# A change to a kernel

A Trainium2 kernel in raw Bass. Each change is traced through the code before it is run; then its result is given, and at the end why.

## The inputs

From the reference program:

~~~python
D_MODEL = 1024
BATCH = 1
SEQ = 512
DEPTH = 2
DEC_BATCH = 8
DEC_SEQ = 8
PAST_LEN = 1024
PAGE_SIZE = 128
N_A_LAYERS = (DEPTH + 1) // 2
N_C_LAYERS = DEPTH // 2
MIX_WIDTH = D_MODEL
S5_WIDTH = MIX_WIDTH // 2
S5_GROUP = 16
S5_GROUPS = S5_WIDTH // S5_GROUP
S5_STATE = 64
S5_DT_MIN = 0.001
S5_DT_MAX = 0.1
MOBA_HEADS = 8
MOBA_HEAD_DIM = (MIX_WIDTH - S5_WIDTH) // MOBA_HEADS
MOBA_BLOCK = 256
MOBA_TOPK = 3
MOBA_QCHUNK = 16
ROPE_THETA = 500000.0
ROPE_DIM = MOBA_HEAD_DIM // 4
HGRN_WIDTH = MIX_WIDTH // 2
HGRN_HEADS = 4
HGRN_HEAD_DIM = HGRN_WIDTH // HGRN_HEADS
HGRN_CHUNK = 64
SB_HEADS = 8
SB_HEAD_DIM = (MIX_WIDTH - HGRN_WIDTH) // SB_HEADS
SB_QBLOCK = 128
IN_A = S5_WIDTH + 3 * MOBA_HEADS * MOBA_HEAD_DIM
IN_C = 4 * HGRN_WIDTH + 3 * SB_HEADS * SB_HEAD_DIM
D_FF = 2816
CONV_W = 3
PLE_DIM = 256
POOL_NUM = 5
POOL_DEN = 4
EPS = 1e-6
NEG = -1e30
kernel_name = 'hybrid_s5_moba_hgrn2_stickbreak_step'
~~~

The reference program's inputs, by name, type and shape:

~~~text
x_prompt: float32 [1, 512, 1024]
x_sample: float32 [8, 8, 1024]
p_prompt: float32 [2, 1, 512, 256]
p_sample: float32 [2, 8, 8, 256]
cache_moba_k: float32 [1, 80, 128, 8, 64]
cache_moba_v: float32 [1, 80, 128, 8, 64]
state_s5_re: float32 [1, 8, 32, 64]
state_s5_im: float32 [1, 8, 32, 64]
state_hgrn: float32 [1, 8, 4, 128, 128]
cache_sb_k: float32 [1, 80, 128, 8, 64]
cache_sb_v: float32 [1, 80, 128, 8, 64]
state_ffn: float32 [2, 8, 2, 5632]
page_table: int32 [8, 8]
g_mix_pre: float32 [2, 1024]
g_mix_post: float32 [2, 1024]
g_ffn_pre: float32 [2, 1024]
g_ffn_post: float32 [2, 1024]
w_ffn_up: float32 [2, 1024, 5632]
w_ffn_conv: float32 [2, 3, 5632]
b_ffn_conv: float32 [2, 5632]
w_ffn_down: float32 [2, 2816, 1024]
w_ple_proj: float32 [2, 256, 1024]
w_ple_gate: float32 [2, 1024, 1024]
g_ple: float32 [2, 1024]
w_in_a: float32 [1, 1024, 2048]
w_out_a: float32 [1, 1024, 1024]
s5_a_re: float32 [1, 32, 64]
s5_a_im: float32 [1, 32, 64]
s5_log_dt: float32 [1, 32]
s5_b_re: float32 [1, 32, 64, 16]
s5_b_im: float32 [1, 32, 64, 16]
s5_c_re: float32 [1, 32, 16, 64]
s5_c_im: float32 [1, 32, 16, 64]
s5_d: float32 [1, 32, 16]
s5_w_glu: float32 [1, 512, 512]
s5_b_glu: float32 [1, 512]
w_in_c: float32 [1, 1024, 3584]
w_out_c: float32 [1, 1024, 1024]
hgrn_lb: float32 [2, 512]
g_hgrn_norm: float32 [1, 128]
~~~

## The kernel

This version passes the check below. Parts that the changes do not touch are left out, as marked.

~~~python
from contextlib import ExitStack
import concourse.bass as bass
import numpy as np
from concourse import mybir
F32 = mybir.dt.float32
F32R = mybir.dt.float32r
I32 = mybir.dt.int32
ALU = mybir.AluOpType
ACT = mybir.ActivationFunctionType
AXX = mybir.AxisListType.X
P = 128
D = 1024
KD = D // P
TP = 512
NB = 8
TS = 8
NS = NB * TS
T = TP + NS
HALF = T // 2
# ... lines 20 to 36 left out
HH = 4
CL = 128
NCL = TP // CL
LEVELS = [64, 32, 16, 8, 4, 2, 1]
# ... lines 41 to 57 left out
CON = {"ident": 0, "ones": P, "rot": 2 * P, "tri": 3 * P}
# ... lines 59 to 62 left out
def build(nc, A):
    with ExitStack() as ctx:
        def sb(name, cols, dt=F32, parts=P):
            return ctx.enter_context(nc.sbuf_tensor("sb_" + name, [parts, cols], dt))
        def sem(name):
            return ctx.enter_context(nc.semaphore(name))
# ... lines 69 to 88 left out
        psum = ctx.enter_context(nc.psum_tensor("psum", [P, 8, 512], F32))
# ... lines 90 to 104 left out
        ident, ones, rot, tri = (con[:, CON[x]:CON[x] + P] for x in ("ident", "ones", "rot", "tri"))
# ... lines 106 to 116 left out
        pe_stage, act_stage, dve_stage = sem("pe_stage"), sem("act_stage"), sem("dve_stage")
        x_in = [sem(f"x_in{k}") for k in range(KD)]
        con_in, vec_in, lcon_in, pages_in = (sem(x) for x in ("con_in", "vec_in", "lcon_in", "pages_in"))
        slab_in = [sem(f"slab_in{i}") for i in range(RING)]
        acc_ready = sem("acc_ready")
        raw_in = [sem(f"raw_in{i}") for i in range(RAW)]
        draw_in = [sem(f"draw_in{i}") for i in range(DRING)]
        wh_ready, wl_ready, xh_ready, xl_ready, part_done, h_new = (
            sem(x) for x in ("wh_ready", "wl_ready", "xh_ready", "xl_ready", "part_done", "h_new"))
        dve_step, act_step, pool_step = sem("dve_step"), sem("act_step"), sem("pool_step")
        sq_ready, rs_ready, sq_sum = sem("sq_ready"), sem("rs_ready"), sem("sq_sum")
        part_sq, part_sum, prod_ready, late_norm = sem("part_sq"), sem("part_sum"), sem("prod_ready"), sem("late_norm")
        stored = sem("stored")
# ... lines 130 to 132 left out
            def do(self, ins):
                self.n += 1
                ins.then_inc(self.s, 1)
                self.eng.wait_ge(self.s, self.base + self.n)
# ... lines 137 to 206 left out
        copied = {"act": sem("act_copied"), "dve": sem("dve_copied")}
# ... lines 208 to 239 left out
        class Loader:
# ... lines 241 to 267 left out
            def free(self, at, n, then):
                held = [u for u in self.until[at:at + n] if u is not None]
                for s in (acc_ready, wl_ready):
                    need = [v for t, v in held if t is s]
                    if need:
                        self.sp.wait_ge(s, max(need))
# ... lines 274 to 278 left out
        def act_split_rhs(e, src, high, after=None):
# ... lines 280 to 418 left out
        def dve_update(e, layer, gain, half, arrive=None, rs=True):
# ... lines 420 to 440 left out
        def act_split_half(e, src, high, half, after=None, ks=range(KD)):
# ... lines 442 to 447 left out
        def dve_split_half(e, src, high, low, half, ks=range(KD)):
# ... lines 449 to 453 left out
        def mm_half(e, out, w, x, half, x_parts=None, ks=range(KD)):
# ... lines 455 to 472 left out
        def pe_sweeps(e, acc, pairs, x, buf, pre):
# ... lines 474 to 476 left out
            for j in range(4):
                pe_sweep_unit(e, t[f"B{j}"], pairs, x, j, 1)
                if j == 0:
                    wait_emptied(e, t["nA"])
                    parts = [z[:, i * HALF:(i + 1) * HALF] for z in (buf[0][2], buf[0][1]) for i in range(2)]
                    pe_sums(e, psum[:, 2 * t["nA"].s, 0:HALF], parts, 4, 2).then_inc(acc_ready, 1)
                if j == 2 and pre:
                    wait_emptied(e, t["pA"])
                    pe_squares(e, psum[:, 2 * t["pA"].s, 0:HALF], 0, range(KD)).then_inc(acc_ready, 1)
        def pe_late_sums(e, t, buf):
            wait_emptied(e, t)
            parts = [z[:, i * HALF:(i + 1) * HALF] for z in (buf[1][2], buf[1][1]) for i in range(2)]
            pe_sums(e, psum[:, 2 * t.s, 0:HALF], parts, 4, 2).then_inc(acc_ready, 1)
# ... lines 490 to 502 left out
        s5_in, bc_in, params_ready, turn_ready = sem("s5_in"), sem("bc_in"), sem("params_ready"), sem("turn_ready")
# ... lines 504 to 614 left out
        u_norm = sem("u_norm")
# ... lines 616 to 645 left out
        def pe_rope(e, acc):
            done = [None] * 8
            for m in range(9):
# ... lines 649 to 655 left out
                if m >= 1:
# ... lines 657 to 659 left out
                    for half in range(2):
                        last = e.eng.matmul(pair(t.s)[:, half, :], rot, zqk[:, m - 1, half * HALF:(half + 1) * HALF],
# ... lines 662 to 773 left out
        def sp_proj_a(ld, n):
# ... lines 775 to 777 left out
            for dst, name in S5_LOADS[3:]:
                ld.sp.dma_start(dst, A[name]).then_inc(bc_in, 16)
            for j in range(4):
                ld.load(4 + j, n + 17)
            ld.sp.dma_start(lcon[:, :], A["lcon"][0]).then_inc(lcon_in, 16)
            ld.sp.dma_start(pages[0:1, :], A["pages"]).then_inc(pages_in, 16)
# ... lines 784 to 790 left out
        kp_full, mt_zero = sem("kp_full"), sem("mt_zero")
        tables_ready, hin_ready, roped = sem("tables_ready"), sem("hin_ready"), sem("roped")
        mt_in = [sem("mt_in0"), sem("mt_in1")]
# ... lines 794 to 937 left out
        def sp_s5_kernels(ld):
            ld.sp.wait_ge(mt_zero, 1)
            for j in range(4):
                ld.sp.wait_ge(kp_full, j + 1)
                for s in range(CH):
                    ld.sp.dma_start(mt[SC * s:SC * s + SC, 8 * j:8 * j + 8, SC * s:P], kp[j % 2][:, :, 0:P - SC * s])\
# ... lines 944 to 1052 left out
        kv_in = [sem(f"kv_in{i}") for i in range(4)]
        queries, k_used, v_used, z_copied, bias_ready, sw_ready, wt_full, wt_ready, rden_ready, o_scaled, ot_full, y_copied = (
            sem(x) for x in ("queries", "k_used", "v_used", "z_copied", "bias_ready", "sw_ready", "wt_full", "wt_ready",
                             "rden_ready", "o_scaled", "ot_full", "y_copied"))
        neg_ready, soft_ready, sub_ready = sem("neg_ready"), sem("soft_ready"), sem("sub_ready")
        def sp_stream(eng, keys, values, layer, gates):
            def pair_of(i, n):
                ids = [[eng.value_load(pages[0:1, bass.ds((2 * i + s) * NPG + g, 1)], min_val=0,
                                       max_val=keys.shape[0] - 1) for g in range(NPG)] for s in range(2)]
                for cache, at, used in ((keys, 0, k_used), (values, 2, v_used)):
                    for s in range(2):
                        dst = kv[at + s]
                        if isinstance(i, int):
                            if at + s in gates:
                                gates[at + s]()
                            if layer == 0 and at + s == 2:
                                dst = h_values
                        if n is not None:
                            eng.wait_ge(used, n + s)
                        for g in range(NPG):
                            src = cache[bass.ds(ids[s][g], 1)]
                            src = src.rearrange("a p n -> p (a n)") if len(cache.shape) == 3 else \
                                src.rearrange("a p c n -> p (a c n)")
                            eng.dma_start(dst[:, g, :], src).then_inc(kv_in[at + s], 16)
            pair_of(0, NB * layer - 1 if layer else None)
            with eng.Fori(1, NPAIR) as i:
                pair_of(i, NB * layer - 1 + 2 * i)
# ... lines 1080 to 1130 left out
        def dve_queries(e):
            v = e.eng
            e.st.do(v.memset(qz_flat, 0.0))
            q = zqk[:, 0:4, TP:T].rearrange("p c (i s t) -> p c i s t", s=2, t=TS)
            for s in range(2):
                for g in range(2):
                    at = 16 * s + 8 * g
                    e.st.do(v.tensor_copy(qz[64 * g:64 * g + 64, :, :, s, at:at + TS], q[64 * g:64 * g + 64, :, :, s, :]))
# ... lines 1139 to 1147 left out
        def dve_outputs(e, i, n, rden):
# ... lines 1149 to 1160 left out
            for s in range(2):
                for g in range(2):
                    at = TP + (2 * i + s) * TS
                    o = s_out[64 * g:64 * g + 64, s * P:(s + 1) * P].rearrange("p (c x) -> p c x", c=4)
                    last = v.tensor_copy(y[64 * g:64 * g + 64, 4:8, at:at + TS], o[:, :, 16 * s + 8 * g:16 * s + 8 * g + TS])
# ... lines 1166 to 1170 left out
        sco_ready, nmx_ready, prob_ready, pn_ready, ptr_ready, pt_ready, o_unit, o_copied = (
            sem(x) for x in ("sco_ready", "nmx_ready", "prob_ready", "pn_ready", "ptr_ready", "pt_ready", "o_unit", "o_copied"))
# ... lines 1173 to 1214 left out
        def act_moba_prompt(e):
# ... lines 1216 to 1219 left out
            act.wait_ge(stored, 16 * 5)
# ... lines 1221 to 1247 left out
        def dve_moba_prompt(e):
            v, do = e.eng, e.st.do
            v.wait_ge(stored, 16 * 5)
# ... lines 1251 to 1320 left out
        TU = 2 + TP + NB * (2 + TS)
# ... lines 1322 to 1329 left out
        fst_in, pt_in, pw_in = sem("fst_in"), sem("pt_in"), sem("pw_in")
        conv_a, conv_d, geg_ready, x_new = sem("conv_a"), sem("conv_d"), sem("geg_ready"), sem("x_new")
# ... lines 1332 to 1347 left out
        def sp_dense(ld, slot0, slabs_n, at, per=1):
# ... lines 1349 to 1423 left out
        def act_up(e, acc):
# ... lines 1425 to 1438 left out
            def pairs_of(i, count):
                for j in range(count):
                    for v in range(2):
# ... lines 1442 to 1448 left out
                        act.activation(u[:, 2:2 + HALF], psum[:, 2 * s, 0:HALF], ACT.Copy)
                        act.activation(u[:, 2 + HALF:2 + TP], psum[:, 2 * s + 1, 0:TP - HALF], ACT.Copy)
                        act.activation(u[:, 2 + TP:TU].rearrange("p (b t) -> p b t", b=NB)[:, :, 2:],
                                       psum[:, 2 * s + 1, TP - HALF:HALF].rearrange("p (b t) -> p b t", b=NB), ACT.Copy)\
# ... lines 1453 to 1462 left out
            pairs_of(0, 4)
            with act.Fori(1, ROUNDS) as i:
                pairs_of(i, 4)
            high_parts(0, 3)
            pairs_of(ROUNDS, REST)
            e.mark()
            act_split_down(e, 1, (acc_ready, n0 + 2 * FT))
            high_parts(12, 15)
            act.wait_ge(geg_ready, g0 + FT)
            high_parts(15, 20)
            act.wait_ge(stored, 16 * (6 if e.downs == 0 else 12))
            high_parts(20, FT)
            e.parts += FT
            e.raws = [x + 2 * FT // RAW for x in raws]
            acc.skip(2 * FT)
            e.ups += 1
        def dve_up(e, acc, layer):
            v = e.eng
            c0 = acc.count["act"]
            g0 = e.ups * FT
# ... lines 1483 to 1492 left out
            def pairs_of(i, count):
                for j in range(count):
                    for w in range(2):
# ... lines 1496 to 1507 left out
                        e.st.do(v.tensor_scalar(cs_, us[:, :, 0:TS], tap[0], tap[3], ALU.mult, ALU.add))
                        v.scalar_tensor_tensor(cv[:, 0:TP], u[:, 1:1 + TP], tap[1], cv[:, 0:TP], ALU.mult, ALU.add)
                        e.st.do(v.scalar_tensor_tensor(cs_, us[:, :, 1:1 + TS], tap[1], cs_, ALU.mult, ALU.add))
                        v.scalar_tensor_tensor(cv[:, 0:TP], u[:, 2:2 + TP], tap[2], cv[:, 0:TP], ALU.mult, ALU.add)
                        last = v.scalar_tensor_tensor(cs_, us[:, :, 2:2 + TS], tap[2], cs_, ALU.mult, ALU.add)
# ... lines 1513 to 1518 left out
                        e.st.do(v.tensor_copy(o[:, 2:18].rearrange("p (b j) -> p b j", j=2), us[:, :, TS:TS + 2]))
# ... lines 1520 to 1545 left out
        def sp_up(ld, n0):
            sp = ld.sp
# ... lines 1548 to 1551 left out
            with sp.Fori(1, ROUNDS) as i:
                for j in range(RING):
                    sp.wait_ge(wl_ready, w0 + j + 1 - RAW + i * RING)
                    sp.dma_start(slabs[:, j % RAW], A["w8"][bass.ds(row + j + i * RING, 1)]
# ... lines 1556 to 1587 left out
        def act_split_down(e, n, used=None):
            slot = n % DRING
            e.eng.wait_ge(draw_in[slot], 16 * (e.downs * ((2 * KD + DRING - 1 - slot) // DRING) + n // DRING + 1))
# ... lines 1591 to 1593 left out
        def act_down(e, acc, buf):
            for m in range(KD):
                t = acc.next("act")
                if m < KD - 1:
                    act_split_down(e, 2 * m + 2, (part_done, KD * e.downs + m + 1))
# ... lines 1599 to 1604 left out
            e.downs += 1
# ... lines 1606 to 1628 left out
        def pe_layer_end(e, acc, layer):
# ... lines 1630 to 1636 left out
            for m in range(KD):
                wait_emptied(e, t[f"p{m}"])
                mm_tile(e, pair(t[f"p{m}"].s), plew[:, m // 4, 2 * (m % 4):2 * (m % 4) + 2], ptile, 2).then_inc(acc_ready, 1)
                if m == 0:
                    wait_emptied(e, t["n"])
                    z = pair(t["n"].s)
                    pe_sums(e, z[:, 0, :], [b[:, 0:HALF] for b in (down_sums[2], down_sums[1])], KD, KD - 2)
                    pe_sums(e, z[:, 1, :], [b[:, HALF:T] for b in (down_sums[2], down_sums[1])], 0, 0).then_inc(acc_ready, 1)
            pe_sweeps(e, acc, gate_pairs, (hh_, hl_), gate_sums, layer + 1 < DEPTH)
            e.layer += 1
        def act_sweep_out(e, t, j, half):
            wait_filled(e, t)
            src = psum[:, 2 * t.s:2 * t.s + 2, 0:HALF]
# ... lines 1650 to 1654 left out
        def act_sweep_gate(e, t, j, half):
            wait_filled(e, t)
            e.eng.activation(a[:, 2 * j:2 * j + 2, COLS[half]], psum[:, 2 * t.s:2 * t.s + 2, 0:HALF], ACT.Sigmoid)\
# ... lines 1658 to 1844 left out
        def sp_layer_end(ld, at, up_stage, pre):
# ... lines 1846 to 1852 left out
            for s in (pe_stage, act_stage, dve_stage):
                ld.sp.wait_ge(s, up_stage)
            plew_row = ld.row + KD
            for j in range(2):
                ld.sp.dma_start(plew[:, j], A["w8"][plew_row + j].rearrange("p (k n) -> p k n", k=KD)).then_inc(pw_in, 16)
# ... lines 1858 to 1870 left out
        def heads(at, n=T):
            return cut(at, HH * n).rearrange("p (h t) -> p h t", h=HH)
        qh, kh, bh, gh = (heads(take(HH * T)) for _ in range(4))
# ... lines 1874 to 1876 left out
        ex = heads(take(HH * T))
        ke = heads(take(HH * T))
        att_at = take(HH * NCL * P)
        att = cut(att_at, HH * NCL * P).rearrange("p (u t) -> p u t", t=CL)
        att_s = cut(take(HH * NS), HH * NS).rearrange("p (h t) -> p h t", h=HH)
        kt_at = take(2048)
        qe = heads(kt_at, HALF)
        kt = cut(kt_at, 2048).rearrange("p (u d) -> p u d", d=P)
        assert scratch <= WX and _c[0] <= 27952, _c[0]
        s0 = a_sb[:, 0:NB * HH * P].rearrange("p (b h v) -> p b h v", b=NB, h=HH)
        sp_state = a_sb[:, NB * HH * P:(NB + 1) * HH * P].rearrange("p (h v) -> p h v", h=HH)
        kt_s = rstd[0:NS, 0:HH * P].rearrange("p (h d) -> p h d", h=HH)
        vx = y_sb[0:NS, 0:HH * NB * P].rearrange("p (h b v) -> p h b v", h=HH, b=NB)
# ... lines 1890 to 1905 left out
        def pe_proj_c(e, acc):
# ... lines 1907 to 1913 left out
            pe_squares(e, psum[:, 2 * t["p"].s, 0:HALF], 1, range(KD)).then_inc(acc_ready, 1)
# ... lines 1915 to 1958 left out
        def act_proj_c(e, acc):
# ... lines 1960 to 1987 left out
            for m in range(12):
# ... lines 1989 to 1993 left out
                if m == 7:
                    for n, g in enumerate(GROUPS):
                        e.eng.wait_ge(b_ready, 2 * n + 2)
                        e.eng.activation(bh[:, g, :], bh[:, g, :], ACT.Ln).then_inc(lf_ready, 1)
        def dve_proj_c(e, acc):
# ... lines 1999 to 2026 left out
            for m in range(8):
# ... lines 2028 to 2033 left out
                do(v.tensor_scalar(bh[:, i, :], kh[:, i, :], oml[:, i:i + 1], lb[:, i:i + 1], ALU.mult, ALU.add))
                v.tensor_scalar(kh[:, i, :], bh[:, i, :], -1.0, 1.0, ALU.mult, ALU.add).then_inc(b_ready, 1)
# ... lines 2036 to 2041 left out
                ld.load(j, n + 9)
            for j in range(4):
                ld.load(4 + j, n + 12)
            ld.splits += 8
            sp_split_first(ld)
            sp_dense_split(ld, 20, n + 32)
# ... lines 2048 to 2055 stand in the diff
            pe = e.eng
            for held in used:
                pe.wait_ge(*held)
            pe.wait_ge(b_ready, HH)
            for u in range(16):
                hh, c = divmod(u, NCL)
                last = pe.matmul(psum[:, 4 + u // 4, (u % 4) * P:(u % 4 + 1) * P], kh[:, hh, c * CL:(c + 1) * CL],
                                 qh[:, hh, c * CL:(c + 1) * CL], start=True, stop=True)
            last.then_inc(dg_ready, 1)
            def level(i):
                w = LEVELS[i]
                for g in range(2):
                    pe.wait_ge(qk_ready, 2 * i + g + 1)
                    for u in range(8):
                        hh, c = 2 * g + u // NCL, u % NCL
                        last = pe.matmul(psum[:, 4 + g, u * 64:(u + 1) * 64], ke[:, hh, c * CL:(c + 1) * CL],
                                         qe[:, hh, c * 64:(c + 1) * 64], start=True, stop=True)
                    if w <= TS // 2:
# ... lines 2074 to 2076 left out
                    if i == 0 and g == 1:
                        for hh in range(HH):
# ... lines 2079 to 2081 left out
            for i in range(len(LEVELS)):
# ... lines 2083 to 2086 left out
        def pe_hgrn(e, acc):
            pe = e.eng
            pe.wait_ge(copied["act"], acc.count["act"])
            for g in range(2):
                pe.wait_ge(kk_ready, g + 1)
                for u in range(8 * g, 8 * g + 8):
                    hh, c = divmod(u, NCL)
                    pe.transpose(psum[:, u // 4, (u % 4) * P:(u % 4 + 1) * P], ke[:, hh, c * CL:(c + 1) * CL], ident)
# ... lines 2095 to 2097 left out
            def states(c):
                for hh in range(HH):
                    last = pe.matmul(psum[:, 5 + c % 2, hh * P:(hh + 1) * P], kt[:, NCL * hh + c, :],
                                     vh[:, c, hh * P:(hh + 1) * P], start=True, stop=True)
                last.then_inc(st_mm, 1)
            def out_of(hh, c):
                return psum[:, hh, c * CL:(c + 1) * CL]
            pe.wait_ge(ktc_ready, 2)
            states(0)
            for hh in range(HH):
                for c in range(NCL):
                    pe.matmul(out_of(hh, c), vh[:, c, hh * P:(hh + 1) * P], att[:, NCL * hh + c, :], start=(c == 0),
                              stop=(c == 0), skip_group_check=True)
            pe.wait_ge(ktc_ready, 3)
            for hh in range(HH):
                pe.matmul(psum[:, 4, hh * NS:(hh + 1) * NS], vhs[0:NS, hh * P:(hh + 1) * P], att_s[0:NS, hh, :],
# ... lines 2114 to 2119 stand in the diff
                        pe.wait_ge(st_new, c)
                    states(c + 1)
                if c:
                    pe.wait_ge(st_new, c)
                    for hh in range(HH):
# ... lines 2125 to 2157 stand in the diff
            act.preload_act_table_set("natural_log_exp_and_others")
            n0 = acc.n
            def level(i):
                for n, g in enumerate(GROUPS):
                    act.wait_ge(ex_ready, 2 * i + n + 1)
                    x = ex[:, g, :] if LEVELS[i] <= TS // 2 else ex[:, g, 0:TP]
                    act.activation(x, x, ACT.Exp).then_inc(exa_ready, 1)
            level(0)
            for j in range(8):
# ... lines 2167 to 2169 left out
                if j + 1 < len(LEVELS):
                    level(j + 1)
                if j == 6:
                    for n, g in enumerate(GROUPS):
                        act.wait_ge(ex_ready, 2 * len(LEVELS) + n + 1)
                        act.activation(ke[:, g, :], ke[:, g, :], ACT.Exp).then_inc(exa_ready, 1)
            e.mark()
        def act_hgrn(e):
            act = e.eng
            act.activation(ex, bh, ACT.Exp).then_inc(exb_ready, 1)
            for n in range(2):
                act.wait_ge(kt_ready, n + 1)
# ... lines 2182 to 2188 stand in the diff
                               ACT.Copy).then_inc(oc_ready, 1)
            for n, g in enumerate(GROUPS):
                act.wait_ge(oc_ready, n + 1)
# ... lines 2192 to 2199 stand in the diff
            v, do = e.eng, e.st.do
            tt = v.tensor_tensor
            L = LCON[1]
            for hh in range(HH):
                v.wait_ge(lf_ready, hh // 2 + 1)
                do(v.tensor_tensor_scan(out=bh[:, hh, :], data0=lcon[:, L["reset"]:L["reset"] + T], data1=bh[:, hh, :],
                                        initial=0.0, op0=ALU.mult, op1=ALU.add))
            v.wait_ge(acc_ready, n0 + 2)
            do(v.memset(ke, 0.0))
            def add_diagonal(g):
                v.wait_ge(dg_ready, 1)
                do(tt(att[:, 8 * g:8 * g + 8, :], psum[:, 4 + 2 * g:6 + 2 * g, :].rearrange("p b (u t) -> p (b u) t", t=CL),
                      ident.unsqueeze(1).to_broadcast([P, 8, CL]), ALU.mult))
            def add_level(i, g):
                w = LEVELS[i]
# ... lines 2215 to 2220 left out
                if i == 0 and g == 1:
                    do(tt(att_s[0:NS], psum[0:NS, 6, 0:HH * NS].rearrange("p (h t) -> p h t", h=HH),
                          ident[0:NS, 0:NS].unsqueeze(1).to_broadcast([NS, HH, NS]), ALU.mult))
                if w <= TS // 2:
                    do(v.copy_predicated(
                        att_s[0:NS, GROUPS[g], :].rearrange("p h (n x) -> p h n x", x=2 * w)[:, :, :, w:],
                        mask[0:NS, 0:32].rearrange("p (n x) -> p n x", x=w).unsqueeze(1).to_broadcast([NS, 2, 32 // w, w]),
                        psum[0:NS, 6 + g, 64 * g:64 * g + 64].rearrange("p (h n x) -> p h n x", h=2, x=w)))
            def columns(i):
                return T if LEVELS[i] <= TS // 2 else TP
            def blocks(z, i, g):
                return z[:, GROUPS[g], 0:columns(i)].rearrange("p h (n x) -> p h n x", x=2 * LEVELS[i])
            def differences(i):
                w = LEVELS[i]
                for g in range(2):
                    bb, xx = blocks(bh, i, g), blocks(ex, i, g)
# ... lines 2237 to 2242 left out
            for i, w in enumerate(LEVELS):
                for g in range(2):
# ... lines 2245 to 2248 left out
                    xx = blocks(ex, i, g)
                    v.wait_ge(exa_ready, 2 * i + g + 1)
                    do(tt(qe[:, GROUPS[g], 0:columns(i) // 2].rearrange("p h (n x) -> p h n x", x=w),
# ... lines 2252 to 2255 left out
                if i + 1 < len(LEVELS):
# ... lines 2257 to 2260 left out
            for g, hs in enumerate(GROUPS):
                add_level(len(LEVELS) - 1, g)
                for z, n, at in ((bh[:, hs, 0:TP], CL, 0), (bh[:, hs, TP:T], TS, TP)):
# ... lines 2264 to 2267 left out
                last.then_inc(ex_ready, 1)
            for g, hs in enumerate(GROUPS):
                v.wait_ge(exa_ready, 2 * len(LEVELS) + g + 1)
                tt(ke[:, hs, :], ke[:, hs, :], kh[:, hs, :], ALU.mult).then_inc(kk_ready, 1)
        def dve_hgrn(e):
            v, do = e.eng, e.st.do
            tt = v.tensor_tensor
# ... lines 2275 to 2308 stand in the diff
                out = y_sb[:, 2 * g * T:(2 * g + 2) * T].rearrange("p (h t) -> p h t", h=2)
                do(v.scalar_tensor_tensor(out, kh[:, hs, :], g_col, ex[:, hs, :], ALU.mult, ALU.mult))
                do(tt(out, out, gh[:, hs, :], ALU.mult))
        z_t, s_t, w_t = ([cut(unit_at + (4 * j + i) * 512, 512) for i in range(4)] for j in range(3))
        r_t = [cut(unit_at + 12 * 512 + i * 384, 384) for i in range(4)]
        assert unit_at + 12 * 512 + 4 * 384 <= 27952
        DUE_C = {"pe": (8, (2, 3, 9, 9, 9, 10)), "act": (8, (4, 5, 6, 8, 9)), "dve": (8, (4, 6, 7, 8, 10, 10))}
        zs_ready, zc_ready, nz_ready, l_ready, sp_ready, tt_ready, d_ready, w_ready, ow_ready, ocp_ready = (
            sem(x) for x in ("zs_ready", "zc_ready", "nz_ready", "l_ready", "sp_ready", "tt_ready", "d_ready", "w_ready",
                             "ow_ready", "ocp_ready"))
        SBU = [(2 * c + hh, j) for c in range(4) for j in (3, 2, 1, 0) for hh in range(2)]
        def pe_sb_prompt(e):
            pe = e.eng
            samples = [pe_sample_pair(e, 1, i) for i in range(NPAIR)]
            def scores(u):
                hh, j = SBU[u]
# ... lines 2325 to 2329 left out
            def sums(u):
                n = TP - P * SBU[u][1]
                b = 2 + u % 2
                pe.wait_ge(sp_ready, u + 1)
                if u >= 2:
                    pe.wait_ge(d_ready, u - 1)
                last = pe.matmul(psum[:, b, 0:P], tri, s_t[u % 4][:, 0:P], start=True, stop=True)
                if n > P:
                    pe.matmul(psum[:, b, P:n], tri, s_t[u % 4][:, P:n], start=True, stop=False)
                    last = pe.matmul(psum[:, b, P:n], ones, r_t[u % 4][:, 0:n - P], start=False, stop=True)
                last.then_inc(tt_ready, 1)
            def outputs(u):
                c, j = SBU[u][0] // 2, SBU[u][1]
# ... lines 2343 to 2345 left out
                for x in (u, u + 1):
                    hh = SBU[x][0]
# ... lines 2348 to 2351 left out
            for u in range(len(SBU) + 4):
                if u + 1 < len(SBU):
                    scores(u + 1)
                if 2 <= u < len(SBU) + 2:
# ... lines 2356 to 2358 left out
                between(samples, u, len(SBU) + 3, DUE_C["pe"])
        def act_sb_prompt(e):
# ... lines 2361 to 2366 left out
            for u in range(len(SBU) + 3):
                if u < len(SBU):
                    n = TP - P * SBU[u][1]
# ... lines 2370 to 2372 left out
                    act.activation(z_t[u % 4][:, 0:n], psum[:, u % 2, 0:n], ACT.Copy, scale=ATT_SCALE).then_inc(zc_ready, 1)
                if 1 <= u <= len(SBU):
                    n, x = TP - P * SBU[u - 1][1], s_t[(u - 1) % 4]
                    act.wait_ge(nz_ready, u)
                    e.st.do(act.activation(x[:, 0:n], x[:, 0:n], ACT.Exp))
                    act.activation(x[:, 0:n], x[:, 0:n], ACT.Ln, bias=one_col).then_inc(l_ready, 1)
                if u >= 3:
                    n, x = TP - P * SBU[u - 3][1], w_t[(u - 3) % 4]
# ... lines 2381 to 2384 left out
                between(samples, u, len(SBU) + 2, DUE_C["act"])
# ... lines 2386 to 2388 left out
        def dve_sb_prompt(e):
# ... lines 2390 to 2393 left out
            causal = lcon[:, LCON[1]["causal"]:LCON[1]["causal"] + P]
            for u in range(len(SBU) + 3):
                if u >= 3:
                    k = u - 3
                    n = TP - P * SBU[k][1]
                    v.wait_ge(tt_ready, k + 1)
# ... lines 2400 to 2405 stand in the diff
                    do(tt(z[:, 0:P], z[:, 0:P], causal, ALU.add))
                    if u >= 4:
# ... lines 2408 to 2419 stand in the diff
                    n = TP - P * j
                    if j:
                        r = r_t[(k + 2) % 4]
                        v.wait_ge(sp_ready, k + 1)
                        if k >= 2:
                            v.wait_ge(tt_ready, k - 1)
# ... lines 2426 to 2428 left out
                between(samples, u, len(SBU) + 2, DUE_C["dve"])
        def act_sb_sample(e, i):
# ... lines 2431 to 2438 left out
            act.activation(x, x, ACT.Ln, bias=one_col).then_inc(soft_ready, 1)
# ... lines 2440 to 2464 left out
        y_stored = sem("y_stored")
        @block.sync
        def _(sp):
            for k in range(KD):
                sp.dma_start(h[:, k], A["x"].rearrange("(k p) t -> p k t", p=P)[:, k]).then_inc(x_in[k], 16)
            sp.dma_start(con[:, :], A["con"]).then_inc(con_in, 16)
            sp.dma_start(small[:, :], A["small"]).then_inc(con_in, 16)
            sp.wait_ge(x_in[5], 16)
            sp.dma_start(vec[:, :], A["vec"]).then_inc(vec_in, 16)
            ld = Loader(sp)
# ... lines 2475 to 2479 left out
            def after_rotation():
                sp.wait_ge(roped, 1)
            def after_states():
                sp.wait_ge(acc_ready, 1 + 12 + 5 + 12 + 16 + 8)
            sp.wait_ge(pages_in, 16)
            sp.wait_ge(acc_ready, 1 + 12 + 5 + 12 + 16)
            sp_stream(sp, A["moba_k"], A["moba_v"], 0, {2: after_rotation, 3: after_states})
            sp_split_first(ld)
            for k in range(KD):
                sp.dma_start(h[:, k], A["x"].rearrange("(k p) t -> p k t", p=P)[:, k]).then_inc(x_in[k], 16)
            at = sp_layer_end(ld, at, 3, True)
            for s in (pe_stage, act_stage, dve_stage):
                sp.wait_ge(s, 2)
            sp.dma_start(lcon[:, :], A["lcon"][1]).then_inc(lcon_in, 16)
# ... lines 2494 to 2506 stand in the diff
                    sp.wait_ge(h_new, (10 + half) * KD + k + 1)
                    sp.dma_start(A["o_h"].rearrange("(k p) t -> p k t", p=P)[:, k, COLS[half]], h[:, k, COLS[half]])\
                        .then_inc(y_stored, 16)
            sp.wait_ge(y_stored, 16 * 2 * KD)
        @block.gpsimd
        def _(eng):
# ... lines 2513 to 2515 left out
            def store(dst, src):
                eng.dma_start(dst, src).then_inc(stored, 16)
                eng_stores[0] += 16
# ... lines 2519 to 2525 left out
            store(A["o_mk"], zqk[:, 4:8, :])
            store(A["o_mv"][0:TP].rearrange("(i p) n -> p i n", p=P), vt)
            store(A["o_mv"][TP:T], vs[0:NS, :])
            store(A["o_s5r"], s5o[0])
            store(A["o_s5i"], s5o[1])
# ... lines 2531 to 2533 left out
            store(A["o_ffn"][0], fo)
            ended(3)
            eng.dma_start(ptile, A["p"][0].rearrange("(k p) t -> p k t", p=P)).then_inc(pt_in, 16)
            ended(4)
            eng.wait_ge(stored, 16 * 6)
            eng.dma_start(s0, A["hgrn_st"]).then_inc(hg_in, 16)
# ... lines 2540 to 2551 stand in the diff
            ended(7)
            eng.dma_start(ptile, A["p"][1].rearrange("(k p) t -> p k t", p=P)).then_inc(pt_in, 16)
            eng.wait_ge(stored, eng_stores[0])
        @block.scalar
        def _(eng):
            e, acc = Engine(eng, act_stage, act_step), Acc()
# ... lines 2558 to 2571 left out
            eng.wait_ge(stored, 16 * 6)
# ... lines 2573 to 2581 left out
        def _(eng):
# ... lines 2583 to 2603 left out
            eng.wait_ge(stored, 16 * 6)
# ... lines 2605 to 2639 left out
def shape_constants():
# ... lines 2641 to 2643 left out
    con[:, CON["ones"]:CON["ones"] + P] = 1.0
# ... lines 2645 to 2649 left out
    con[:, 4 * P:4 * P + NB] = r[:, None] // TS == np.arange(NB)[None, :]
    lcon = np.zeros((2, P, NLCON), np.float32)
    pos = np.concatenate([np.arange(TP), np.tile(PAST + np.arange(TS), NB)]).astype(np.float32)
# ... lines 2653 to 2660 left out
    kb, kt = np.divmod(np.arange(NS), TS)
    qs, qt = r // 16 % 2, r % TS
# ... lines 2663 to 2668 left out
    lcon[1, :, c["reset"]:c["reset"] + T] = np.where(t < TP, t % CL != 0, t % TS != 0)
    for i, w in enumerate(LEVELS):
# ... lines 2671 to 2684 left out
    A = {}
# ... lines 2686 to 2736 left out
OUTS = {
    "o_h": (D, T), "o_mk": (P, 4, T), "o_mv": (T, 512), "o_s5r": (P, GP, 9), "o_s5i": (P, GP, 9),
    "o_hg": (P, HH * (NB + 1), P), "o_sk": (P, 4, T), "o_sv": (T, 512), "o_ffn": (DEPTH, P, 2 * FT, 2 + 2 * NB),
}
def kernel(**inputs):
# ... lines 2742 to 2745 left out
    A = {n: nc.dram_tensor(n, v.shape, mybir.dt.from_np(v.dtype), kind="ExternalInput").ap() for n, v in arrays.items()}
    for n, shape in OUTS.items():
        A[n] = nc.dram_tensor(n, shape, F32, kind="ExternalOutput").ap()
    build(nc, A)
    r = run_bass_kernel_spmd(nc, [arrays], core_ids=[0]).results[0]
    def keys(v, n):
        v = v.transpose(2, 1, 0).reshape(T, NH, HD)
        return v[:TP].reshape(1, 1, TP, NH, HD), v[TP:].reshape(1, NB, TS, NH, HD)
    def vals(v):
        return v[:TP].reshape(1, 1, TP, NH, HD), v[TP:].reshape(1, NB, TS, NH, HD)
# ... lines 2756 to 2761 left out
    hg = r["o_hg"].transpose(1, 0, 2)
    ffn = r["o_ffn"].transpose(0, 3, 2, 1).reshape(DEPTH, 2 + 2 * NB, 2 * DFF)
    out = (hout[:TP].reshape(1, TP, D), hout[TP:].reshape(NB, TS, D),
           mk[0], mv[0], sr[0], si[0], hg[:HH].reshape(1, 1, HH, P, P), sk[0], sv[0], ffn[:, None, :2],
           mk[1], mv[1], sr[1], si[1], hg[HH:].reshape(1, NB, HH, P, P), sk[1], sv[1],
           ffn[:, 2:].reshape(DEPTH, NB, 2, 2 * DFF))
    return tuple(np.ascontiguousarray(v) for v in out)
~~~

## The check

Each version is built for the chip and then run in the instruction-level simulator with its race detector on. The run must end, and the outputs must be finite and agree with the reference within bounds. A version can fail by a data race, a semaphore race, a deadlock, NaN or inf, wrong values, a read of memory that it has not written, or a refusal by the build. The simulator fills memory that was never written with NaN and refuses most reads of bytes that still belong to an earlier tile.

## Change 1, to the kernel above

~~~diff
--- before.py
+++ after.py
@@ -2048,8 +2048,10 @@
         lf_ready, b_ready, dg_ready, ex_ready, exa_ready, qk_ready, lv_ready, kk_ready, kt_ready, ktc_ready = (
             sem(x) for x in ("lf_ready", "b_ready", "dg_ready", "ex_ready", "exa_ready", "qk_ready", "lv_ready", "kk_ready",
                              "kt_ready", "ktc_ready"))
-        st_mm, st_new, vx_ready, sk_mm, sk_new, os_ready, oc_ready, osq_ready, ors_ready = (
-            sem(x) for x in ("st_mm", "st_new", "vx_ready", "sk_mm", "sk_new", "os_ready", "oc_ready", "osq_ready", "ors_ready"))
+        st_mm, st_new, vx_ready, sk_mm, sk_new, so_used, os_ready, oc_ready, osq_ready, ors_ready = (
+            sem(x) for x in ("st_mm", "st_new", "vx_ready", "sk_mm", "sk_new", "so_used", "os_ready", "oc_ready", "osq_ready",
+                             "ors_ready"))
+        SK_BANK = (7, 7, 7, 7, 7, 7, 5, 6)
         hg_in, exb_ready, qx_ready = sem("hg_in"), sem("exb_ready"), sem("qx_ready")
         GROUPS = (slice(0, 2), slice(2, 4))
         def pe_levels(e, acc, used):
@@ -2114,6 +2116,18 @@
                           start=(hh == 0), stop=False, skip_group_check=True)
             pe.wait_ge(hg_in, 16)
             pe.wait_ge(qx_ready, 1)
+            def sample_state(n):
+                hh, g = divmod(n, 2)
+                if n == 0:
+                    pe.wait_ge(vx_ready, 1)
+                if SK_BANK[n] == 7 and n:
+                    pe.wait_ge(sk_new, n)
+                if SK_BANK[n] == 5:
+                    pe.wait_ge(st_new, NCL - 1)
+                if SK_BANK[n] == 6:
+                    pe.wait_ge(st_new, NCL)
+                pe.matmul(psum[:, SK_BANK[n], :], kt_s[:, hh, :], vx[:, hh, 4 * g:4 * g + 4, :], start=True, stop=True)\
+                  .then_inc(sk_mm, 1)
             for c in range(NCL):
                 if c + 1 < NCL:
                     if c:
@@ -2125,33 +2139,26 @@
                         last = pe.matmul(out_of(hh, c), sp_state[:, hh, :], qh[:, hh, c * CL:(c + 1) * CL], start=False,
                                          stop=True, skip_group_check=True)
                     last.then_inc(os_ready, 1)
+                if c in (1, 2):
+                    sample_state(2 * c - 1)
                 for b in range(NB):
                     last = pe.matmul(psum[:, 4, c * NS + b * TS:c * NS + (b + 1) * TS], s0[:, b, c, :],
                                      qh[:, c, TP + b * TS:TP + (b + 1) * TS], start=False, stop=True, skip_group_check=True)
-            last.then_inc(os_ready, 1)
-            def sample_state(hh):
-                for g in range(2):
-                    last = pe.matmul(psum[:, (5, 6, 7, 4)[2 * (hh % 2) + g], :], kt_s[:, hh, :], vx[:, hh, 4 * g:4 * g + 4, :],
-                                     start=True, stop=True)
-                last.then_inc(sk_mm, 1)
+                last.then_inc(so_used, 1)
+                if c + 1 < NCL:
+                    sample_state(2 * c)
+            for n in range(5, 8):
+                sample_state(n)
             def norm_sums(g):
                 pe.wait_ge(osq_ready, g + 1)
+                if g:
+                    pe.wait_ge(sk_new, 2 * HH)
                 for i, hh in enumerate((2 * g, 2 * g + 1)):
                     for half in range(2):
-                        last = pe.matmul(psum[:, 2 * i + half, 0:HALF], ones, bh[:, hh, half * HALF:(half + 1) * HALF],
+                        last = pe.matmul(psum[:, 4 * g + 2 * i + half, 0:HALF], ones, bh[:, hh, half * HALF:(half + 1) * HALF],
                                          start=True, stop=True)
                 last.then_inc(ors_ready, 1)
-            pe.wait_ge(vx_ready, 1)
-            pe.wait_ge(st_new, NCL)
-            sample_state(0)
-            pe.wait_ge(oc_ready, 2)
-            sample_state(1)
             norm_sums(0)
-            pe.wait_ge(sk_new, 1)
-            sample_state(2)
-            pe.wait_ge(sk_new, 2)
-            sample_state(3)
-            pe.wait_ge(exa_ready, 2 * len(LEVELS) + 3)
             norm_sums(1)
         def act_levels(e, acc):
             act = e.eng
@@ -2182,7 +2189,7 @@
                 act.activation(kt[:, 8 * n:8 * n + 8, :].rearrange("p (b u) d -> p b (u d)", b=2), psum[:, 2 * n:2 * n + 2, :],
                                ACT.Copy).then_inc(ktc_ready, 1)
             act.activation(kt_s, psum[0:NS, 4, :].rearrange("p (h d) -> p h d", h=HH), ACT.Copy).then_inc(ktc_ready, 1)
-            act.wait_ge(os_ready, NCL)
+            act.wait_ge(so_used, NCL)
             for g in GROUPS:
                 act.activation(kh[:, g, 0:TP], psum[:, g, :], ACT.Copy)
                 act.activation(kh[:, g, TP:T], psum[:, 4, g.start * NS:g.stop * NS].rearrange("p (h t) -> p h t", h=2),
@@ -2192,8 +2199,9 @@
                 act.activation(bh[:, g, :], kh[:, g, :], ACT.Square).then_inc(osq_ready, 1)
             for n, g in enumerate(GROUPS):
                 act.wait_ge(ors_ready, n + 1)
-                act.wait_ge(sk_new, 2 * n + 2)
-                e.st.do(act.activation(ex[:, g, :].rearrange("p h (a n) -> p (h a) n", a=2), psum[:, 0:4, 0:HALF], ACT.Ln,
+                act.wait_ge(st_new, NCL)
+                act.wait_ge(sk_new, 4 * n + 4)
+                e.st.do(act.activation(ex[:, g, :].rearrange("p h (a n) -> p (h a) n", a=2), psum[:, 4 * n:4 * n + 4, 0:HALF], ACT.Ln,
                                        scale=1.0 / P, bias=eps_col))
                 act.activation(ex[:, g, :], ex[:, g, :], ACT.Exp, scale=-0.5).then_inc(exa_ready, 1)
         def dve_levels(e, n0):
@@ -2275,34 +2283,39 @@
             v.wait_ge(exb_ready, 1)
             tt(qh, qh, ex, ALU.mult).then_inc(qx_ready, 1)
             blk = con[0:NS, 4 * P:4 * P + NB]
+            def prompt_state(c):
+                v.wait_ge(st_mm, c + 1)
+                v.wait_ge(os_ready, c)
+                for hh in range(HH):
+                    last = v.scalar_tensor_tensor(sp_state[:, hh, :], sp_state[:, hh, :],
+                                                  ex[:, hh, (c + 1) * CL - 1:(c + 1) * CL],
+                                                  psum[:, 5 + c % 2, hh * P:(hh + 1) * P], ALU.mult, ALU.add)
+                last.then_inc(st_new, 1)
+                v.wait_ge(st_new, c + 1)
+            def sample_state(n):
+                hh, g = divmod(n, 2)
+                v.wait_ge(sk_mm, n + 1)
+                v.wait_ge(so_used, hh + 1)
+                for b in range(4 * g, 4 * g + 4):
+                    at = TP + (b + 1) * TS - 1
+                    last = v.scalar_tensor_tensor(s0[:, b, hh, :], s0[:, b, hh, :], ex[:, hh, at:at + 1],
+                                                  psum[:, SK_BANK[n], (b % 4) * P:(b % 4 + 1) * P], ALU.mult, ALU.add)
+                last.then_inc(sk_new, 1)
+            v.wait_ge(st_mm, 1)
+            v.tensor_copy(sp_state, psum[:, 5, :].rearrange("p (h v) -> p h v", h=HH)).then_inc(st_new, 1)
             for c in range(NCL):
-                v.wait_ge(st_mm, c + 1)
-                if c:
-                    v.wait_ge(os_ready, c)
-                if c == 0:
-                    v.tensor_copy(sp_state, psum[:, 5, :].rearrange("p (h v) -> p h v", h=HH)).then_inc(st_new, 1)
-                else:
-                    for hh in range(HH):
-                        last = v.scalar_tensor_tensor(sp_state[:, hh, :], sp_state[:, hh, :],
-                                                      ex[:, hh, (c + 1) * CL - 1:(c + 1) * CL],
-                                                      psum[:, 5 + c % 2, hh * P:(hh + 1) * P], ALU.mult, ALU.add)
-                    last.then_inc(st_new, 1)
-                v.wait_ge(st_new, c + 1)
-                if c == 0:
-                    v.wait_ge(ktc_ready, 3)
                 last = tt(vx[:, c, :, :], vhs[0:NS, c * P:(c + 1) * P].unsqueeze(1).to_broadcast([NS, NB, P]),
                           blk.unsqueeze(2).to_broadcast([NS, NB, P]), ALU.mult)
             last.then_inc(vx_ready, 1)
-            v.wait_ge(os_ready, NCL)
-            for hh in range(HH):
-                v.wait_ge(sk_mm, hh + 1)
-                for b in range(NB):
-                    at = TP + (b + 1) * TS - 1
-                    bank = (5, 6, 7, 4)[2 * (hh % 2) + b // 4]
-                    last = v.scalar_tensor_tensor(s0[:, b, hh, :], s0[:, b, hh, :], ex[:, hh, at:at + 1],
-                                                  psum[:, bank, (b % 4) * P:(b % 4 + 1) * P], ALU.mult, ALU.add)
-                last.then_inc(sk_new, 1)
-            v.wait_ge(sk_mm, HH)
+            v.wait_ge(st_new, 1)
+            sample_state(0)
+            for c in range(1, NCL):
+                prompt_state(c)
+                if c + 1 < NCL:
+                    sample_state(2 * c - 1)
+                    sample_state(2 * c)
+            for n in range(5, 8):
+                sample_state(n)
             g_col = vec[:, NVEC + VEC["g_hgrn"]:NVEC + VEC["g_hgrn"] + 1]
             for g, hs in enumerate(GROUPS):
                 v.wait_ge(exa_ready, 2 * len(LEVELS) + 3 + g)
@@ -2400,6 +2413,12 @@
                     if k >= 4:
                         v.wait_ge(ow_ready, k - 3)
                     tt(w_t[k % 4][:, 0:n], z_t[k % 4][:, 0:n], psum[:, 2 + k % 2, 0:n], ALU.subtract).then_inc(d_ready, 1)
+                if 1 <= u <= len(SBU):
+                    k = u - 1
+                    n, x = TP - P * SBU[k][1], s_t[k % 4]
+                    v.wait_ge(l_ready, k + 1)
+                    v.scalar_tensor_tensor(x[:, 0:n], z_t[k % 4][:, 0:n], 0.0, x[:, 0:n], ALU.max, ALU.add)\
+                     .then_inc(sp_ready, 1)
                 if u < len(SBU):
                     n, z = TP - P * SBU[u][1], z_t[u % 4]
                     v.wait_ge(zc_ready, u + 1)
@@ -2408,12 +2427,6 @@
                         v.wait_ge(tt_ready, u - 3)
                     v.scalar_tensor_tensor(s_t[u % 4][:, 0:n], z[:, 0:n], -1.0, z[:, 0:n], ALU.mult, ALU.min)\
                      .then_inc(nz_ready, 1)
-                if 1 <= u <= len(SBU):
-                    k = u - 1
-                    n, x = TP - P * SBU[k][1], s_t[k % 4]
-                    v.wait_ge(l_ready, k + 1)
-                    v.scalar_tensor_tensor(x[:, 0:n], z_t[k % 4][:, 0:n], 0.0, x[:, 0:n], ALU.max, ALU.add)\
-                     .then_inc(sp_ready, 1)
                 if 1 <= u <= len(SBU):
                     k = u - 1
                     j, x = SBU[k][1], s_t[k % 4]
@@ -2494,13 +2507,15 @@
             sp_proj_c(ld, at)
             at += 32
             sp_split_first(ld)
+            def after_sample_states():
+                sp.wait_ge(sk_new, 2 * HH)
+                sp.wait_ge(stored, 16 * 12)
             def after_recurrence():
                 for s in (pe_stage, act_stage, dve_stage):
                     sp.wait_ge(s, 5)
-                sp.wait_ge(stored, 16 * 11)
             for s in (pe_stage, act_stage, dve_stage):
                 sp.wait_ge(s, 4)
-            sp_stream(sp, A["sb_k"], A["sb_v"], 1, {1: after_recurrence})
+            sp_stream(sp, A["sb_k"], A["sb_v"], 1, {1: after_sample_states, 2: after_recurrence})
             sp_layer_end(ld, at, 7, False)
             for half in range(2):
                 for k in range(KD):
@@ -2540,12 +2555,15 @@
             store(A["o_sk"], zqk[:, 4:8, :])
             store(A["o_sv"][0:TP].rearrange("(i p) n -> p i n", p=P), vt)
             store(A["o_sv"][TP:T], vs[0:NS, :])
+            o_samples = A["o_hg"][:, HH:, :].rearrange("p (b h) v -> p b h v", b=NB)
+            eng.wait_ge(sk_new, 4)
+            store(o_samples[:, :, GROUPS[0], :], s0[:, :, GROUPS[0], :])
             eng.wait_ge(st_new, NCL)
             store(A["o_hg"][:, 0:HH, :], sp_state)
-            eng.wait_ge(sk_new, HH)
-            store(A["o_hg"][:, HH:, :].rearrange("p (b h) v -> p b h v", b=NB), s0)
+            eng.wait_ge(sk_new, 2 * HH)
+            store(o_samples[:, :, GROUPS[1], :], s0[:, :, GROUPS[1], :])
             ended(6)
-            eng.wait_ge(stored, 16 * 11)
+            eng.wait_ge(stored, 16 * 12)
             eng.dma_start(fst, A["ffn_st"][1]).then_inc(fst_in, 16)
             ended(7)
             store(A["o_ffn"][1], fo)
~~~

### Trace

1. The hunks, in order.
 - Semaphores: `so_used` added, `SK_BANK = (7,7,7,7,7,7,5,6)` added.
 - PE `pe_hgrn`: eight single-bank sample products interleaved with the prompt loop. `so_used` is counted per head, the last `os_ready` increment goes, and `norm_sums(1)` moves to banks 4-7.
 - ACT: waits `so_used`, then `st_new` and `sk_new` 4n+4, and reads banks 4n..4n+3.
 - DVE `dve_hgrn`: prompt and sample updates interleaved, with the `ktc_ready` wait and the final `sk_mm` wait gone.
 - DVE `dve_sb_prompt`: the softplus sum on `s_t[k % 4]` moves ahead of the `nz_ready` block.
 - SP: kv gate 1 waits `sk_new` 8 and `stored` 16*12; gate 2 waits the stages.
 - gpsimd: the sample-state store becomes two stores, and the later wait goes from 16*11 to 16*12.

2. PE against DVE, run by hand.
 - c=0: PE issues `states(1)` into bank 6, gives `so_used`=1, then n=0 waits `vx_ready` 1. DVE needs only `st_mm` 1 for the copy and then builds vx, so this moves. DVE sample 0 waits `sk_mm` 1 and `so_used` 1, and gives `sk_new`=1.
 - c=1: PE has `st_new` 1, writes `states(2)` into bank 5, gives `os_ready`=1, and n=1 waits `sk_new` 1. DVE `prompt_state(1)` waits `st_mm` 2 and `os_ready` 1 and gives `st_new`=2, then takes sample 1. PE gives `so_used`=2, and n=2 waits `sk_new` 2.
 - c=2: `st_new` 2, bank 6 rewritten by `states(3)`, `os_ready`=2, n=3 waits 3, `so_used`=3, n=4 waits 4.
 - c=3: `st_new` 3, `os_ready`=3, `so_used`=4. Then n=5 waits `sk_new` 5, n=6 waits `st_new` 3, n=7 waits `st_new` 4.
 No cycle appears in these counts.

3. Are banks 5, 6 and 7 free when a sample product lands? Bank 5 last held `states(2)`, consumed by `prompt_state(2)`, which gives `st_new` 3 = NCL-1. Bank 6 held `states(3)`, consumed at `st_new` 4. Bank 7 was last read by the level code, through `do`, before `kk_ready`, and PE waited for `kk_ready` 2. Within n=0..5 each product waits `sk_new` n. All three are ordered.

4. Can DVE overwrite `s0[:, b, hh]` while PE still reads it? PE reads head c in trip c and then gives `so_used` c+1. DVE waits `so_used, hh + 1`. The same wait brings `hg_in` with it, since PE waited `hg_in` 16 first, so the loaded bytes are present.

5. The removed DVE wait on `ktc_ready` 3 stood before the vx writes. kt_s, which PE reads in n=0, is still covered: PE itself waits `ktc_ready, 3` before the bank 4 products. Whether vx in `y_sb` needed that wait for an older reader lies in left-out lines. The removed `v.wait_ge(sk_mm, HH)` only repeated the old loop's own last wait, `sk_mm` hh + 1 at hh = 3, which protected vx from the final writes to `y_sb`; `sample_state(7)` waits `sk_mm` 8, which is the last product, so that order is kept.

6. `os_ready` now reaches only 3. Its printed waiters are `prompt_state(c)` for c up to 3. ACT's wait moved to `so_used` 4, which follows every product into banks 0-4, because matmuls complete in program order (the Trainium skill's TensorE page).

7. Norm sums. `norm_sums(0)` writes banks 0-3 after `osq_ready` 1. ACT's copies out of banks 0-4 for both groups precede that Square on ACT, whose queue is strict FIFO by the Trainium skill's PSUM page, and the Square's increment comes after both. `norm_sums(1)` writes banks 4-7 after `sk_new` 8 and `osq_ready` 2, when the last bank readers are done. ACT's Ln slice `4 * n:4 * n + 4` ends at bank 8, within bounds. Its write of ex in group n waits `st_new` 4 and `sk_new` 4 or 8, so heads 0-1 or 2-3 are finished with ex. Dropping PE's wait on `exa_ready` is sound because the banks differ.

8. `dve_sb_prompt`: at trip u the sum waits `l_ready` u. ACT gives it in its own trip u, after `zc_ready` for u and `nz_ready` u, the latter given by DVE in trip u-1. ACT needs nothing from DVE's trip u at that point, so no cycle. The buffers `s_t[(u-1) % 4]` and `s_t[u % 4]` differ.

9. The number of stores. Layer 0 gives `o_mk`, `o_mv` twice, `o_s5r`, `o_s5i` = 5, then `o_ffn[0]` = 6. Then `o_sk`, `o_sv` twice = 9. The state stores were two (11) and are now three (12). `o_ffn[1]` was the 12th and becomes the 13th. SP's and gpsimd's `16 * 12` match the new count, and gpsimd's own closing wait uses `eng_stores[0]`.

10. Does every other waiter on `stored` follow? `act_up` is outside the diff and has `act.wait_ge(stored, 16 * (6 if e.downs == 0 else 12))` just before `high_parts(20, FT)`. In layer 0 the 6 is exactly `store(A["o_ffn"][0], fo)`. In layer 1 `e.downs` is 1, so the value is 12, formerly exactly `store(A["o_ffn"][1], fo)`. Now 12 is met by the last state store, long before.

11. Is there another order? `o_ffn[1]` is issued after `ended(7)`, which follows ACT's `e.mark()` in `act_up`. After the mark and up to `high_parts(20, FT)` ACT waits, `stored` apart, only for `draw_in`, `acc_ready` and `geg_ready` up to g0+FT. None of these depends on the DMA having read `fo`. So ACT's `high_parts(20, FT)` and the DMA read of `fo` are unordered in layer 1. The body of `high_parts` and the address of `fo` are left out; the placement of the wait between parts 15-20 and 20-FT, with the ffn store as its exact target in both layers, indicates that parts from 20 on share bytes with `fo`.

12. Could this instead be a semaphore race? gpsimd waits `stored` 16*12 before it issues the 13th store, so the value 192 is met only by the first twelve. It is a memory race, not an ambiguous count.

13. The kv gates: kv[1] now opens before stage 5. `after_sample_states` covers s0 and its stores; whether kv[1] overlaps anything else is in left-out lines.

14. Weighing: the recurrence reshaping holds on all counts traced. The stale 12 in `act_up` loses the order between the `fo` store and the ACT writes that it guarded. The forecast is a data race in the layer 1 feed-forward part; the residual doubt is the unseen overlap.

Verdict before the run: it fails with a data race (chance of passing: 8 in 100).

### Result

The version failed with a data race.

~~~text
RaceCondition: Single-core race (core 0)
WRITE(sb_arena_r) without proper synchronization with prior op READ(sb_arena) that updates stored to 208, but this WRITE only waited on stored >= 192. The prior op is SDMA packets on SWDGE queue 0 (qPoolDynamic) engines 0,1,2,3,4,5,6,7,8,9,10,11,12,13,14,15 (#19 on engine 0).
Prior Instruction I-1928 :  PL DMACopy wait:S[dve_stage]>=7 out=[dt.float32@o_ffn_set+101376:[[792, 128], [1, 792]]] in=[dt.float32@sb_arena_set+18056:[[27952, 128], [1, 792]]] queue=qPoolDynamic mode=Copy oob_is_err=True cce_op=AluOpType.bypass single_packet=False ant_dge_precooked=False  update:S[stored]+=16
Current Instruction I-3980 : ACT Activation wait:S[geg_ready]>=43 out=[dt.float32r@sb_arena_r_set+17600:[[27952, 128], [1, 576]]] in=[dt.float32@sb_arena_set+11520:[[27952, 128], [1, 576]], 0, 1, 0] func=ActivationFunctionType.Copy  update:S[xh_ready]++1
~~~

## Trying a fix

Steps 9 to 11 found this fault. The READ is the 13th store, `store(A["o_ffn"][1], fo)`, which raises `stored` to 208 = 16*13; the WRITE to `sb_arena_r` is ACT's, in `act_up`, behind the stale `16 * (6 if e.downs == 0 else 12)`, that is 192. The layer 1 count has to become 13.

~~~diff
--- before.py
+++ after.py
@@ -1471,5 +1471,5 @@
             act.wait_ge(geg_ready, g0 + FT)
             high_parts(15, 20)
-            act.wait_ge(stored, 16 * (6 if e.downs == 0 else 12))
+            act.wait_ge(stored, 16 * (6 if e.downs == 0 else 13))
             high_parts(20, FT)
             e.parts += FT
~~~

With 13 the ACT wait again has the `fo` store as its last counted store, as 6 still has in layer 0. gpsimd issues that store after `ended(7)`, and ACT's mark in `act_up` stands before the wait, so no cycle shows. The other printed `stored` waits of 5, 6 and 12 fit the new count. What remains is a stale count in a left-out line, or a second race over the earlier kv[1] load or the `y_sb` writes. Chance of passing: 85 in 100.

The patched version passed the check.

The pass confirms the count. `else 13` restores the order that 192 gave before the split, so the patch cures the fault; the patched version was not run on a chip. The wait adds no more order than the version before the change had, and the patch gives up no part of the change. The printed lines show no other stale count. The pass also shows no race at kv[1] or `y_sb`, which the forecast left open over left-out lines.

## Why change 1 failed

The rule that decides is in the Trainium skill's DMA page: a DMA's data is known to have moved only at its full completion count. Where nothing else orders the access, a wait on a cumulative semaphore must therefore count the increment of the DMA that it guards against. Before the change the 12th store was `store(A["o_ffn"][1], fo)`, so the wait for 192 in `act_up` was its completion.

A chip would be harmed too: nothing holds ACT back until the DMA has read `fo`, so `o_ffn[1]` could carry overwritten bytes (not run).

The trace in hindsight. The verdict before the run was right and for the right cause. Steps 9 to 11 decided it. Step 3 is false where it says "Within n=0..5 each product waits `sk_new` n": the code has `if SK_BANK[n] == 7 and n:`, so product 0 waits `vx_ready` 1 and no `sk_new`; only 1 to 5 do. Its conclusion stands, as bank 7 had no earlier sample product. Step 11 inferred the overlap from the placement of the wait and its exact target, since the lines that would show it are left out; the message confirms it. The vx doubt in step 5 and the kv[1] doubt in step 13 rested on left-out lines; the patched version keeps both places and passes, so the checker finds no fault there.

To carry over. When a change adds, splits or removes an operation that increments a cumulative semaphore, recount the target of every later wait on it in all engines, including functions the diff leaves alone, such as a per-layer constant in `act_up`.
